# A change to a kernel

A Trainium2 kernel in raw Bass. Each change is traced through the code before it is run; then its result is given, and at the end why.

## The inputs

From the reference program:

~~~python
D_MODEL = 1024
BATCH = 1
SEQ = 256
DEPTH = 2
DEC_BATCH = 8
DEC_SEQ = 4
PAST_LEN = 256
PAGE_SIZE = 128
N_HEADS = 8
HEAD_DIM = D_MODEL // N_HEADS
IDX_HEADS = 8
IDX_DIM = 64
IDX_TOPK = 256
IDX_QBLOCK = 64
ATTN_SCALE = HEAD_DIM ** -0.5
ATTN_SPLITS = (N_HEADS * HEAD_DIM,
               2 * N_HEADS * HEAD_DIM,
               3 * N_HEADS * HEAD_DIM,
               3 * N_HEADS * HEAD_DIM + IDX_HEADS * IDX_DIM,
               3 * N_HEADS * HEAD_DIM + IDX_HEADS * IDX_DIM + IDX_DIM)
ATTN_IN = 3 * N_HEADS * HEAD_DIM + IDX_HEADS * IDX_DIM + IDX_DIM + IDX_HEADS
GM_CHUNK = 128
GM_WIDTH = D_MODEL
GM_GROUPS = 8
GM_GROUP_DIM = GM_WIDTH // GM_GROUPS
D_FF = 2816
N_EXPERTS = 8
TOP_K_EXPERTS = 2
D_FF_EXPERT = 3584
N_ATTN_LAYERS = (DEPTH + 1) // 2
N_GMLP_LAYERS = DEPTH // 2
EPS = 1e-6
NEG = -1e30
kernel_name = 'dsa_gmlp_hybrid_step'
~~~

The reference program's inputs, by name, type and shape:

~~~text
x_prompt: float32 [1, 256, 1024]
x_sample: float32 [8, 4, 1024]
cache_k: float32 [1, 20, 128, 8, 128]
cache_v: float32 [1, 20, 128, 8, 128]
cache_kidx: float32 [1, 20, 128, 64]
page_table: int32 [8, 2]
norm_mix: float32 [2, 1024]
norm_ffn: float32 [2, 1024]
attn_w_in: float32 [1, 1024, 3656]
attn_g_q: float32 [1, 128]
attn_g_k: float32 [1, 128]
attn_g_kidx: float32 [1, 64]
attn_w_out: float32 [1, 1024, 1024]
gm_w_in: float32 [1, 1024, 2048]
gm_ln_g: float32 [1, 1024]
gm_ln_b: float32 [1, 1024]
gm_w_s: float32 [1, 8, 128, 128]
gm_b_s: float32 [1, 8, 128]
gm_w_out: float32 [1, 1024, 1024]
ffn_w_gate: float32 [1, 1024, 2816]
ffn_w_up: float32 [1, 1024, 2816]
ffn_w_down: float32 [1, 2816, 1024]
moe_w_router: float32 [1, 1024, 8]
moe_w_gate: float32 [1, 8, 1024, 3584]
moe_w_up: float32 [1, 8, 1024, 3584]
moe_w_down: float32 [1, 8, 3584, 1024]
~~~

## The kernel

This version passes the check below. Parts that the changes do not touch are left out, as marked.

~~~python
# ... lines 1 to 3 stand in the diff
from concourse.alu_op_type import AluOpType as ALU
F32 = mybir.dt.float32
F32R = mybir.dt.float32r
I32 = mybir.dt.int32
ACT = mybir.ActivationFunctionType
AX = mybir.AxisListType
P = 128
D = 1024
KD = D // P
NP = 256
NSEQ, TS = 8, 4
NS = NSEQ * TS
T = NP + NS
ROWS = [P, P, NS]
H, HD = 8, 128
IH, ID = 8, 64
PAST = 256
PAGES = PAST // P
WS = PAST + TS
# ... lines 23 to 25 left out
E = 8
CH = 512
NCH = DFE // CH
SLOT = KD * CH
RING = 7
EPS = 1e-6
NEG = -1e30
MARK = -3e38
MARKED = -2e38
# ... lines 35 to 39 left out
WRING = 4
# ... lines 41 to 53 left out
class Bank:
# ... lines 55 to 57 left out
    def add(self, name, consumer):
        self.index[name] = len(self.order)
        self.order.append(consumer)
    def ap(self, name):
        return self.banks[self.index[name] % len(self.banks)]
    def full(self, name):
        return self.full_sem, self.index[name] + 1
    def freed(self, name):
        n = self.index[name]
        who = self.order[n]
        return self.freed_sem[who], self.order[:n + 1].count(who)
    def free_sem(self, name):
        return self.freed_sem[self.order[self.index[name]]]
    def room(self, engine, name):
        n = self.index[name] - len(self.banks)
        if n >= 0:
            who = self.order[n]
            engine.wait_ge(self.freed_sem[who], self.order[:n + 1].count(who))
def build(nc, a, out):
    ctx = ExitStack()
    def sem(name):
        return ctx.enter_context(nc.semaphore(name))
    def sb(name, shape, dt=F32, stack=None):
        return (stack or ctx).enter_context(nc.sbuf_tensor(name, shape, dt))
    def both(name, shape, stack=None):
# ... lines 83 to 89 stand in the diff
    iota = sb("iota", [P, P])
    epst = sb("epst", [P, 1])
    trunk = ExitStack()
    xT = sb("xT", [P, KD, T], stack=trunk)
    hT, hT_r = both("hT", [P, KD, T], trunk)
    bmask = sb("bmask", [NS, NSEQ], stack=trunk)
    rep4 = sb("rep4", [TS, NS], stack=trunk)
    gT = sb("gT", [P, 35], stack=trunk)
    rt = sb("rt", [P, T], stack=trunk)
    early = ExitStack()
    under = ExitStack()
    hE, hE_r = both("hE", [P, KD, T], under)
    under.close()
    tok = sb("tok", [P, 3, D], stack=early)
    vmask3 = sb("vmask3", [NS, TS, NSEQ], stack=early)
    vmask = sb("vmask", [NS, TS], stack=early)
    selm = sb("selm", [P, 2, NS], stack=early)
    rep32 = sb("rep32", [NS, P], stack=early)
    rep8 = sb("rep8", [IH, P], stack=early)
    small = sb("small", [35, P], stack=early)
    wi = sb("wi", [P, 2, IH], stack=early)
    wiT = sb("wiT", [IH, NS], stack=early)
    selw = sb("selw", [P, 2, NS], stack=early)
    kiT = sb("kiT", [P, T], stack=early)
    kitok = sb("kitok", [P, 3, ID], stack=early)
    sc0 = sb("sc0", [P, P], stack=early)
    sc1 = sb("sc1", [P, NP], stack=early)
    scs = sb("scs", [NS, WS], stack=early)
    m8 = sb("m8", [P, 8], stack=early)
    madd_s = sb("madd_s", [NS, PAST + NS], stack=early)
    madd_t = sb("madd_t", [NS, TS], stack=early)
    maddr = sb("maddr", [P, PAST + NS], stack=early)
# ... lines 122 to 140 stand in the diff
    rt2 = sb("rt2", [P, 2, T], stack=early)
    qkv = ExitStack()
    wde = sb("wde", [P, WRING, 1024], F32R, stack=qkv)
    qkv.close()
    KT = sb("KT", [P, 2, H, P], stack=early)
# ... lines 146 to 148 left out
    pt_i = sb("pt_i", [1, NSEQ * PAGES], I32, stack=early)
# ... lines 150 to 205 left out
    a_full, a_act, a_dve = sem("a_full"), sem("a_act"), sem("a_dve")
    b_full, b_act, b_dve = sem("b_full"), sem("b_act"), sem("b_dve")
    A = Bank(banks[0:6], a_full, {"act": a_act, "dve": a_dve})
    B = Bank(banks[6:8], b_full, {"act": b_act, "dve": b_dve})
    w_in = [sem(f"w_in{i}") for i in range(RING)]
    x_in = [sem(f"x_in{i}") for i in range(3)]
    par_in, pt_in, kip_in, gm_in, wr_in, ws_in = (sem(n) for n in
# ... lines 213 to 219 stand in the diff
    kt_free, part_used = sem("kt_free"), sem("part_used")
    stored = sem("stored")
    ln_ok, lnroot, ws_ok, wsS_ok = (sem(n) for n in ("ln_ok", "lnroot", "ws_ok", "wsS_ok"))
    mk_ok, mix_ok, ln_bad = (sem(n) for n in ("mk_ok", "mix_ok", "ln_bad"))
    moe_zero, neg_m1, ex_ok, sel_ok, items_ok = (sem(n) for n in ("moe_zero", "neg_m1", "ex_ok", "sel_ok", "items_ok"))
    d_head, d_tail, p_tail, d_used = (sem(n) for n in ("d_head", "d_tail", "p_tail", "d_used"))
    h_head, h_tail, hh_head, hh_tail = (sem(n) for n in ("h_head", "h_tail", "hh_head", "hh_tail"))
    q_head, q_tail, q_used = sem("q_head"), sem("q_tail"), sem("q_used")
    t_full, pg_full, ga_full, sc_full = (sem(n) for n in ("t_full", "pg_full", "ga_full", "sc_full"))
    heTh_ok, xgh_ok, hoh_ok, yh_ok = (sem(n) for n in ("heTh_ok", "xgh_ok", "hoh_ok", "yh_ok"))
    sg_ok, he_ok, heT_ok, xg_ok, pickT_ok, y_ok, pick_ok, sc_ok = (sem(n) for n in
        ("sg_ok", "he_ok", "heT_ok", "xg_ok", "pickT_ok", "y_ok", "pick_ok", "sc_ok"))
    NU = 6
    unit_tile = [0, 0, 1, 1, 1, 1]
# ... lines 234 to 259 stand in the diff
            A.add(("v", m, half), "act")
    for m in range(3):
        for half in range(2):
            A.add(("kt", m, half), "act")
    B.add("st", "act")
    B.add("stn", "act")
    NPG = NSEQ * PAGES
# ... lines 267 to 336 left out
        last = min(4 * i + 3, NFB - 1)
# ... lines 338 to 352 left out
    def w3(name, n=CH, k=KD, ring=ring):
        return ring[slot[name]][:, 0:k * n].rearrange("p (k f) -> p k f", k=k)
# ... lines 355 to 370 left out
    VQ0 = first_of["v", 0]
    FD0, GV0, GU0, GO0 = (first_of[t] for t in (("fd", 0, 0), ("gv", 0), ("gu", 0), ("go", 0)))
    def in_tile(n, ring=ring):
# ... lines 374 to 377 left out
        return w3(tile, width, ring=ring)[:, :, P * q:P * q + P]
# ... lines 379 to 390 left out
    def half_of(g, h, ring=ring):
# ... lines 392 to 406 left out
    x_prompt, x_sample = a["x_prompt"][0], a["x_sample"].rearrange("b t d -> (b t) d")
    n_pool = a["cache_k"].shape[1]
# ... lines 409 to 415 left out
    o_ki = (out["kidx_prompt"][0].rearrange("n s d -> (n s) d"),
# ... lines 417 to 419 left out
    def rows_of(pair, m):
        return pair[0][P * m:P * m + P, :] if m < 2 else pair[1]
    block = ctx.enter_context(nc.Block())
    @block.sync
    def _(sp):
# ... lines 425 to 439 stand in the diff
            elif name == "kiwi":
                t = tile_cols(s, SMALLW)
                sp.dma_start(t[:, :, 0:ID], cols(w_att, KI0, ID)).then_inc(got, 16)
                sp.dma_start(t[:, :, ID:2 * ID], cols(w_att, KI0, ID)).then_inc(got, 16)
                sp.dma_start(t[:, :, 2 * ID:SMALLW], cols(w_att, WI0, IH)).then_inc(got, 16)
            elif name[0] in ("q", "k", "v"):
# ... lines 446 to 454 stand in the diff
                    sp.dma_start(ring[s][:, D * j:D * j + D], src).then_inc(got, 16)
            elif name[0] == "wo":
                sp.dma_start(tile_cols(s, CH), cols(w_o, CH * name[1], CH)).then_inc(got, 16)
            elif name[0] in ("fg", "fu"):
                w = w_fg if name[0] == "fg" else w_fu
                width = min(CH, DFF - CH * name[1])
                sp.dma_start(tile_cols(s, width), cols(w, CH * name[1], width)).then_inc(got, 16)
            elif name[0] == "fd":
                _, half, part = name
                k = min(8, NFB - 8 * part)
                src = w_fd[1024 * part:1024 * part + P * k, CH * half:CH * half + CH]
                sp.dma_start(ring[s][:, 0:k * CH].rearrange("p (k f) -> p k f", k=k),
                             src.rearrange("(k p) f -> p k f", p=P)).then_inc(got, 16)
            elif name[0] in ("gv", "gu"):
                c0 = (D if name[0] == "gv" else 0) + CH * name[1]
                sp.dma_start(tile_cols(s, CH), cols(w_gi, c0, CH)).then_inc(got, 16)
            elif name[0] == "go":
                sp.dma_start(tile_cols(s, CH), cols(w_go, CH * name[1], CH)).then_inc(got, 16)
        def expert_tile(e, g, kind, c):
            s, got = expert_slot(g), w_in[expert_slot(g)]
            if kind != DOWN:
                w = a["moe_w_gate" if kind == GATE else "moe_w_up"][0]
                src = w[bass.ds(e, 1), :, CH * c:CH * c + CH].rearrange("o (k p) f -> p (o k) f", p=P)
                sp.dma_start(tile_cols(s, CH), src).then_inc(got, 16)
# ... lines 479 to 483 left out
        for g, (kind, c) in enumerate(PRO + BODY):
            if g < RING:
                sp.wait_ge(*stream[N0 + g - RING][1])
            else:
                sp.wait_ge(q_used, U0 + 2 * (g - RING + 1))
            expert_tile(c // NCH, g, kind, c % NCH)
        sp.wait_ge(items_ok, 1)
# ... lines 491 to 500 left out
    def _(pool):
        done = [0]
        def link(ins):
            done[0] += 1
            ins.then_inc(pchain, 1)
            pool.wait_ge(pchain, done[0])
# ... lines 507 to 514 left out
        select(ident[:], ALU.not_equal, 1.0, 0, [[-1, P]], 1).then_inc(const, 1)
# ... lines 516 to 526 left out
        select(rep4[:].rearrange("k (b t) -> k b t", t=TS), ALU.not_equal, 1.0, 0, [[0, NSEQ], [-1, TS]], 1)
        select(upper[:], ALU.is_ge, 0.0, -1, [[1, P]], -1)
        select(bmask[:], ALU.is_ge, 0.0, 0, [[-TS, NSEQ]], 1)
        link(select(vmask3[:], ALU.is_ge, 0.0, 0, [[-1, TS], [-TS, NSEQ]], 1))
        select(bmask[:], ALU.is_ge, 0.0, TS - 1, [[TS, NSEQ]], -1)
        select(vmask3[:], ALU.is_ge, 0.0, TS - 1, [[0, TS], [TS, NSEQ]], -1)
# ... lines 533 to 556 stand in the diff
        select(sc1[:], ALU.is_ge, NEG, P, [[-1, NP]], 1).then_inc(masked, 1)
        pool.wait_ge(*A.freed(("wst", 1)))
        select(wsT[:], ALU.is_ge, 0.0, 0, [[0, 8], [1, P]], -1).then_inc(ws_ok, 1)
        pool.wait_ge(*A.freed(("go", KD - 1)))
# ... lines 561 to 564 left out
    def _(act):
        nonlocal N_STORED
        done = [0]
        def link(ins):
            done[0] += 1
            ins.then_inc(achain, 1)
            act.wait_ge(achain, done[0])
        def copy(dst, src):
            return nc.scalar.activation(dst, src, ACT.Copy)
        def store(dst, src):
            nonlocal N_STORED
            N_STORED += 1
            act.dma_start(dst, src).then_inc(stored, 16)
        split = [0]
        def heads_before(stop):
            while split[0] < stop:
                n = split[0]
                act.wait_ge(*arrived_at[quarters[n][0]])
                ahead, first = (WRING, 0) if n < F0 else (WD, F0)
                if n >= first + ahead:
                    act.wait_ge(d_used, n - ahead + 1)
                copy(its_heads(n), in_tile(n)).then_inc(d_head, 1)
                split[0] += 1
        def h_heads(ready, seen, src=hL):
            for c in range(KD):
# ... lines 590 to 621 stand in the diff
                h, r = 2 * p + j, slice(ID * j, ID * j + ID)
# ... lines 623 to 660 stand in the diff
                act.wait_ge(*B.full(("qkn", j)))
                if j >= 2:
# ... lines 663 to 668 stand in the diff
            for m in range(3):
                r = ROWS[m]
                copy(tok[0:r, m, CH * half:CH * half + CH], A.ap(("v", m, half))[0:r, :]).then_inc(a_act, 1)
        act.wait_ge(*A.freed(("v", 2, 1)))
        for m in range(3):
            store(rows_of(o_v, m), tok[0:ROWS[m], m, :])
        for m in range(3):
            for half in range(2):
                act.wait_ge(*A.full(("kt", m, half)))
                r = ROWS[m]
                copy(ktok[0:r, m, CH * half:CH * half + CH], A.ap(("kt", m, half))[0:r, :]).then_inc(a_act, 1)
# ... lines 680 to 689 left out
        def take_kt(n):
# ... lines 691 to 693 left out
            copy(KT[:, n % 2, 0:4, :], A.ap(("ktr", n, 0))[:].rearrange("p (h s) -> p h s", h=4)).then_inc(a_act, 1)
        take_kt(0)
        for b in range(NSEQ):
# ... lines 697 to 699 left out
            if 1 <= b <= NU:
# ... lines 701 to 704 left out
                copy(PT[:, u % 2, :], A.ap(("pt", u))[:]).then_inc(a_act, 1)
# ... lines 706 to 783 left out
        for m in range(3):
            act.wait_ge(neg_m1, m + 1)
            nc.scalar.activation(ex[0:ROWS[m], m, :], lg[0:ROWS[m], m, 0:E], ACT.Exp,
                                 bias=cden[0:ROWS[m], m, 0:1]).then_inc(ex_ok, 1)
# ... lines 788 to 853 left out
    def _(dve):
        v = nc.vector
        done = [0]
        def link(ins):
            done[0] += 1
            ins.then_inc(chain, 1)
            dve.wait_ge(chain, done[0])
# ... lines 861 to 868 left out
        def h_tail_of(c):
            turned[0] += 1
            dve.wait_ge(h_head, turned[0])
            v.tensor_tensor(hL_r[:, c, :], hL[:, c, :], hT_r[:, c, :].bitcast(F32), ALU.subtract).then_inc(h_tail, 1)
        def norm(n, xt_ready, dst=None):
            if xt_ready:
                dve.wait_ge(*xt_ready)
            v.tensor_tensor(hT[:, 4:8, :], xT[:, 4:8, :], xT[:, 4:8, :], ALU.mult).then_inc(sq_dve, 1)
            dve.wait_ge(*B.freed(("ssq", n)))
            link(v.reciprocal(rt[:], rt[:]))
            for c in range(KD):
                v.scalar_tensor_tensor(out=(hT if dst is None else dst)[:, c, :], in0=xT[:, c, :],
                                       scalar=gT[:, 8 * n + c:8 * n + c + 1],
                                       in1=rt[:], op0=ALU.mult, op1=ALU.mult).then_inc(h_ready, 1)
                if dst is hL and c >= 1:
                    h_tail_of(c - 1)
            if dst is hL:
                h_tail_of(KD - 1)
# ... lines 887 to 900 stand in the diff
                h, r = 2 * p + j, slice(ID * j, ID * j + ID)
# ... lines 902 to 943 stand in the diff
                link(v.max(m8[0:NS, :], scs[:]))
                if last:
                    link(v.memset(m8[0:NS, 1:8], MARK))
                link(v.match_replace(scs[:], m8[0:NS, :], scs[:], MARK))
                yield
            dve.wait_ge(masked, 1)
            for scx in (sc0, sc1):
                for r in range(TOPK_P // 8):
                    link(v.max(m8[:], scx[:]))
                    link(v.match_replace(scx[:], m8[:], scx[:], MARK))
                    yield
            v.tensor_scalar(sc0[:], sc0[:], MARKED, NEG, ALU.is_gt, ALU.mult).then_inc(smask_ok, 1)
            v.tensor_scalar(sc1[:], sc1[:], MARKED, NEG, ALU.is_gt, ALU.mult).then_inc(smask_ok, 1)
            link(v.tensor_scalar(scs[:], scs[:], MARKED, NEG, ALU.is_gt, ALU.mult))
            link(v.tensor_tensor(scs[:, PAST:WS], scs[:, PAST:WS], madd_t[:], ALU.min))
            v.tensor_copy(madd_s[:, 0:PAST], scs[:, 0:PAST])
            link(v.tensor_scalar(scs[:, PAST:WS], scs[:, PAST:WS], NEG, None, ALU.subtract))
            own = madd_s[:, PAST:PAST + NS].rearrange("p (b t) -> p b t", t=TS)
            link(v.tensor_tensor(own, scs[:, PAST:WS].unsqueeze(1).broadcast_to([NS, NSEQ, TS]),
# ... lines 963 to 978 stand in the diff
                next(choosing, None)
        for _ in choosing:
            pass
        def softmax_in(u, rows, nh, w, bank, mask):
            half = sm[0:rows, u % 2, 0:nh * w].rearrange("p (h w) -> p h w", h=nh)
            if u >= 2:
                dve.wait_ge(*A.full(("pt", u - 2) if u - 2 < NU else ("spt", u - 2 - NU)))
            v.tensor_tensor(half, bank[0:rows, 0:nh * w].rearrange("p (h w) -> p h w", h=nh),
                            mask.unsqueeze(1).broadcast_to([rows, nh, w]), ALU.add).then_inc(a_dve, 1)
# ... lines 988 to 993 left out
        def softmax_out(u, rows, nh, w, half):
            dve.wait_ge(exp_ok, u + 1)
            link(v.reciprocal(st[0:rows, 2 * (u % 2) + 1, 4:4 + nh], st[0:rows, 2 * (u % 2) + 1, 0:nh]))
            v.tensor_tensor(half, half, st[0:rows, 2 * (u % 2) + 1, 4:4 + nh].unsqueeze(2).broadcast_to([rows, nh, w]),
                            ALU.mult).then_inc(p_ok, 1)
        def take_kt(n):
# ... lines 1000 to 1002 left out
            v.tensor_copy(KT[:, n % 2, 4:8, :], A.ap(("ktr", n, 1))[:].rearrange("p (h s) -> p h s", h=4))\
             .then_inc(a_dve, 1)
# ... lines 1005 to 1056 left out
        for m in range(3):
# ... lines 1058 to 1064 left out
            ins = v.bn_aggr(mv[0:r, m, 0:2], bn[0:r, m, :])
# ... lines 1066 to 1107 left out
        v.tensor_copy(lg[:, 0:2, 0:E], A.ap("rt")[:, 0:2 * E].rearrange("p (m e) -> p m e", m=2))
        v.tensor_copy(lg[0:NS, 2, 0:E], A.ap("rt")[0:NS, 2 * E:3 * E]).then_inc(a_dve, 1)
        dve.wait_ge(*A.freed("rt"))
        for m in range(3):
# ... lines 1112 to 1116 left out
            ins = v.tensor_scalar(sel[0:r, m, :], wk[0:r, m, 0:E], MARKED, None, ALU.is_lt)
# ... lines 1118 to 1218 left out
    def _(pe):
        mm = nc.tensor.matmul
        tr = nc.tensor.transpose
        def weights(name):
            pe.wait_ge(*arrived_at[name])
        def ssq(n):
            B.room(pe, ("ssq", n))
            pe.wait_ge(sq_act, n + 1)
            pe.wait_ge(sq_dve, n + 1)
            for c in range(KD):
                last = mm(B.ap(("ssq", n))[:, 0:T], ones[:], hT[:, c, :], start=(c == 0), stop=(c == KD - 1))
            last.then_inc(b_full, 1)
        def project(group, tile, col, ready, rhs=hT, k=KD, width=P, ncols=T):
            A.room(pe, group)
            for c in range(k):
                if ready is not None:
                    pe.wait_ge(ready[0], ready[1] + c)
                last = mm(A.ap(group)[0:width, 0:ncols], tile[:, c, col:col + width], rhs[:, c, 0:ncols],
                          start=(c == 0), stop=(c == k - 1))
            last.then_inc(a_full, 1)
# ... lines 1239 to 1244 left out
        def project_split(group, n, tails, ready=None):
# ... lines 1246 to 1254 left out
            last.then_inc(a_full, 1)
        def to_tokens(group, src, m, half, ready):
# ... lines 1257 to 1261 left out
            last.then_inc(a_full, 1)
        def project_tokens_split(name, half, n0, tails, seen=None):
            for m in range(3):
                A.room(pe, (name, m, half))
            for q in range(QU):
                pe.wait_ge(*its_tails_ready(n0 + q))
                if seen is not None:
                    pe.wait_ge(h_tail, seen + 2 * q + 2)
                w_h, w_l = its_heads(n0 + q), in_tile(n0 + q, ring_r)
                for m in range(3):
# ... lines 1272 to 1277 left out
                    if q == QU - 1:
                        last.then_inc(a_full, 1)
                read.then_inc(d_used, 1)
        start_counters(pe, q_used)
        pe.wait_ge(const, 1)
        pe.wait_ge(par_in, 16 * 8)
        tr(A.ap("par")[:, 0:35], small[:], ident[0:35, 0:35]).then_inc(a_full, 1)
        for m in range(3):
            pe.wait_ge(x_in[m], 16)
        for c in range(KD):
# ... lines 1288 to 1299 stand in the diff
        A.room(pe, "wi")
        for m in range(2):
            for c in range(KD):
                mm(A.ap("wi")[:, IH * m:IH * m + IH], hE[:, c, P * m:P * m + P], kw[:, c, 2 * ID:SMALLW],
                   start=(c == 0), stop=(c == KD - 1))
        for c in range(KD):
            last = mm(A.ap("wi")[0:IH, 64:64 + NS], kw[:, c, 2 * ID:SMALLW], hE[:, c, NP:T],
# ... lines 1307 to 1318 stand in the diff
            for j in range(4):
# ... lines 1320 to 1358 stand in the diff
            mm(B.ap(("qkn", n))[:, 0:T], ones[:], sq2[:, n % 2, :], start=True, stop=True).then_inc(b_full, 1)
        for n in range(16):
# ... lines 1361 to 1366 stand in the diff
        for m in range(3):
            for half in range(2):
                to_tokens(("kt", m, half), kT, m, half, A.freed(("qk", 15)))
        def keys_turn(n):
            weights(("kp", n // 4))
            page = ring[slot[("kp", n // 4)]][:, D * (n % 4):D * (n % 4) + D]
            for q in range(2):
# ... lines 1374 to 1377 left out
                last.then_inc(a_full, 1)
        def keys_dot(n):
            b, pg = n // 2, n % 2
# ... lines 1381 to 1386 left out
            if n == NPG - 1:
                last.then_inc(b_full, 1)
# ... lines 1389 to 1393 left out
        for b in range(NSEQ):
            if b < NU:
# ... lines 1396 to 1400 left out
                last.then_inc(a_full, 1)
# ... lines 1402 to 1661 left out
def kernel(**inputs):
# ... lines 1663 to 1666 left out
    arrays, ins, outs = {}, {}, {}
    for name in INS:
        x = np.ascontiguousarray(inputs[name])
        arrays[f"in_{name}"] = x
        ins[name] = nc.dram_tensor(f"in_{name}", x.shape, mybir.dt.from_np(x.dtype), kind="ExternalInput").ap()
    for name, shape in OUTS.items():
        outs[name] = nc.dram_tensor(f"out_{name}", shape, F32, kind="ExternalOutput").ap()
# ... lines 1674 to 1677 left out
~~~

## The check

Each version is built for the chip and then run in the instruction-level simulator with its race detector on. The run must end, and the outputs must be finite and agree with the reference within bounds. A version can fail by a data race, a semaphore race, a deadlock, NaN or inf, wrong values, a read of memory that it has not written, or a refusal by the build. The simulator fills memory that was never written with NaN and refuses most reads of bytes that still belong to an earlier tile.

## Change 1, to the kernel above

~~~diff
--- before.py
+++ after.py
@@ -1,3 +1,4 @@
+import itertools
 from contextlib import ExitStack
 import concourse.bass as bass
 from concourse import mybir
@@ -83,7 +84,19 @@
         with ExitStack() as under:
             bits12 = sb(name + "_r", shape, F32R, stack=under)
         return sb(name, shape, stack=stack), bits12
-    ring, ring_r = zip(*(both(f"ring{i}", [P, SLOT]) for i in range(RING)))
+    rings = [both(f"ring{i}", [P, SLOT]) for i in range(RING - 2)]
+    idx = ExitStack()
+    qiz = sb("qiz", [P, IH, T], stack=idx)
+    qix = sb("qix", [P, NSEQ, IH, TS], stack=idx)
+    kipT = sb("kipT", [P, NSEQ * PAGES, P], stack=idx)
+    kip = sb("kip", [P, NSEQ * PAGES, 2, ID], stack=idx)
+    kisq = sb("kisq", [P, T], stack=idx)
+    rls = sb("rls", [P, 2, WS], stack=idx)
+    selm4 = sb("selm4", [P, 2, NS, IH], stack=idx)
+    idx.close()
+    assert IH * T + NSEQ * NS + 2 * NSEQ * PAGES * P + T + 2 * WS + 2 * NS * IH <= 2 * SLOT
+    rings += [both(f"ring{i}", [P, SLOT]) for i in range(RING - 2, RING)]
+    ring, ring_r = zip(*rings)
     ident = sb("ident", [P, P])
     ones = sb("ones", [P, P])
     upper = sb("upper", [P, P])
@@ -122,19 +135,12 @@
     big = sb("big", [P, 6 * CH], stack=early)
     rl = big[:].rearrange("p (g c) -> p g c", g=6)
     ktok = big[:].rearrange("p (m c) -> p m c", m=3)
+    kieps = big[:, KD * T:KD * T + T]
+    xin = ktok
+    hN = big[:, 0:KD * T].rearrange("p (k t) -> p k t", k=KD)
     stS = big[:, 0:CH]
     stN = big[0:NS, CH:CH + H * NS]
     sPT = big[:, 2 * CH:2 * CH + 6 * P].rearrange("p (g c) -> p g c", g=2)
-    idx = ExitStack()
-    qiz = sb("qiz", [P, IH, T], stack=idx)
-    qix = sb("qix", [P, NSEQ, IH, TS], stack=idx)
-    kip = sb("kip", [P, NSEQ * PAGES, 2, ID], stack=idx)
-    kipT = sb("kipT", [P, NSEQ * PAGES, P], stack=idx)
-    kip0 = sb("kip0", [P, NSEQ * PAGES, ID], stack=idx)
-    kisq = sb("kisq", [P, T], stack=idx)
-    rls = sb("rls", [P, 2, WS], stack=idx)
-    selm4 = sb("selm4", [P, 2, NS, IH], stack=idx)
-    idx.close()
     qT = sb("qT", [P, H, T], stack=early)
     kT = sb("kT", [P, H, T], stack=early)
     sq2 = sb("sq2", [P, 2, T], stack=early)
@@ -213,7 +219,8 @@
         ("par_in", "pt_in", "kip_in", "gm_in", "wr_in", "ws_in"))
     const, zeros, chain, achain, pchain = (sem(n) for n in ("const", "zeros", "chain", "achain", "pchain"))
     sq_act, sq_dve, root, h_ready = (sem(n) for n in ("sq_act", "sq_dve", "root", "h_ready"))
-    par_ok, kisq_ok, kiroot, kiT_ok, kip2_ok = (sem(n) for n in ("par_ok", "kisq_ok", "kiroot", "kiT_ok", "kip2_ok"))
+    par_ok, kisq_ok, kiroot, kiT_ok, kip2_ok, kieps_ok = (sem(n) for n in ("par_ok", "kisq_ok", "kiroot", "kiT_ok", "kip2_ok", "kieps_ok"))
+    hg_ready = sem("hg_ready")
     score_ok, masked, smask_ok, selw_ok = (sem(n) for n in ("score_ok", "masked", "smask_ok", "selw_ok"))
     qsq, qroot, qk_ok = (sem(n) for n in ("qsq", "qroot", "qk_ok"))
     neg_ok, exp_ok, p_ok = (sem(n) for n in ("neg_ok", "exp_ok", "p_ok"))
@@ -234,26 +241,29 @@
     unit_heads = [range(0, 4), range(4, 8), range(0, 2), range(2, 4), range(4, 6), range(6, 8)]
     A.add("par", "dve")
     for c in range(KD):
-        A.add(("xt", c), "act" if c % 2 == 0 else "dve")
+        A.add(("xt", c), "dve")
     B.add(("ssq", 0), "act")
     for p in range(4):
         A.add(("qi", p), "act" if p % 2 == 0 else "dve")
     A.add("ki", "dve")
     A.add("wi", "dve")
     B.add("kissq", "act")
-    A.add("wrep", "dve")
     for q in range(4):
         A.add(("kipt", q), "act")
-    A.add("kio", "act")
-    for g in range(2):
-        A.add(("iss", g), "act")
-    A.add("isel", "dve")
-    for g in range(6):
-        A.add(("is", g), "act")
     for n in range(16):
         A.add(("qk", n), "dve")
         if n:
             B.add(("qkn", n - 1), "act")
+        if n == 0:
+            A.add("wrep", "dve")
+            A.add("kio", "act")
+            for g in range(2):
+                A.add(("iss", g), "act")
+        elif n < 4:
+            if n == 1:
+                A.add("isel", "dve")
+            for g in range(2 * n - 2, 2 * n):
+                A.add(("is", g), "act")
     B.add(("qkn", 15), "act")
     for half in range(2):
         for m in range(3):
@@ -425,15 +435,22 @@
         sp.dma_start(pt_i[0:1, :], a["page_table"].rearrange("(o b) n -> o (b n)", o=1)).then_inc(pt_in, 16)
         for m in range(1, 3):
             src = x_prompt[P * m:P * m + P, :] if m < 2 else x_sample
-            sp.dma_start(tok[0:ROWS[m], m, :], src).then_inc(x_in[m], 16)
-        pages = None
+            sp.dma_start(xin[0:ROWS[m], m, :], src).then_inc(x_in[m], 16)
         for n, (name, _) in enumerate(stream):
             if n >= RING:
                 sp.wait_ge(*stream[n - RING][1])
             if n == 1:
                 sp.wait_ge(par_in, 16 * 8)
             if n == 3:
-                sp.wait_ge(kip_in, 16 * NSEQ * PAGES)
+                sp.wait_ge(pt_in, 16)
+                for j in range(NSEQ * PAGES):
+                    pg = sp.value_load(pt_i[0:1, j:j + 1], min_val=0, max_val=n_pool - 1)
+                    sp.dma_start(kip[:, j, 0, :], a["cache_kidx"][0][bass.ds(pg, 1), :, :].rearrange("o s d -> (o s) d"))\
+                      .then_inc(kip_in, 16)
+            if n == RING - 2:
+                sp.wait_ge(*A.full(("is", 5)))
+                sp.wait_ge(*A.freed("wrep"))
+                sp.wait_ge(*A.freed("isel"))
             s, got = n % RING, w_in[n % RING]
             if name == "qi":
                 sp.dma_start(tile_cols(s, CH), cols(w_att, QI0, CH)).then_inc(got, 16)
@@ -446,9 +463,6 @@
                 c0 = {"q": Q0, "k": K0, "v": V0}[name[0]] + CH * name[1]
                 sp.dma_start(tile_cols(s, CH), cols(w_att, c0, CH)).then_inc(got, 16)
             elif name[0] in ("kp", "vp"):
-                if pages is None:
-                    sp.wait_ge(pt_in, 16)
-                    pages = True
                 for j in range(2 * PAGES):
                     pg = sp.value_load(pt_i[0:1, 4 * name[1] + j:4 * name[1] + j + 1], min_val=0, max_val=n_pool - 1)
                     src = cache[name[0]][bass.ds(pg, 1), :, :].rearrange("o s c -> (o s) c")
@@ -533,24 +547,17 @@
         nc.gpsimd.iota(iota[:], [[1, P]], base=0, channel_multiplier=0,
                        allow_small_or_imprecise_dtypes=True).then_inc(const, 1)
         pool.wait_ge(kip_in, 16 * NSEQ * PAGES)
-        for j in range(2):
-            last = nc.gpsimd.tensor_copy(kip[:, :, j, :], kip0[:, :, :])
-        last.then_inc(kip2_ok, 1)
+        nc.gpsimd.tensor_copy(kip[:, :, 1, :], kip[:, :, 0, :]).then_inc(kip2_ok, 1)
         def tail_of(n):
             pool.wait_ge(d_head, n + 1)
             nc.gpsimd.tensor_tensor(in_tile(n, ring_r), in_tile(n), its_heads(n).bitcast(F32), ALU.subtract)\
               .then_inc(p_tail, 1)
-        pool.wait_ge(*A.full("wi"))
-        for c in range(KD):
-            pool.wait_ge(h_head, c + 1)
-            nc.gpsimd.tensor_tensor(hE_r[:, c, :], hE[:, c, :], hT_r[:, c, :].bitcast(F32), ALU.subtract)\
-              .then_inc(h_tail, 1)
-        for n in range(7):
+        for n in range(13):
             tail_of(n)
         pool.wait_ge(score_ok, 2)
         select(sc0[:], ALU.is_ge, NEG, 0, [[-1, P]], 1)
         select(sc1[:], ALU.is_ge, NEG, P, [[-1, NP]], 1).then_inc(masked, 1)
-        for n in range(7, VQ0):
+        for n in range(13, VQ0):
             tail_of(n)
         pool.wait_ge(smask_ok, 2)
         select(sc0[:], ALU.is_ge, NEG, 0, [[-1, P]], 1)
@@ -590,32 +597,25 @@
                 act.wait_ge(ready, seen + c + 1)
                 copy(hT_r[:, c, :], src[:, c, :]).then_inc(h_head, 1)
         start_counters(act, pickT_ok)
-        act.dma_start(tok[:, 0, :], x_prompt[0:P, :]).then_inc(x_in[0], 16)
+        act.dma_start(xin[:, 0, :], x_prompt[0:P, :]).then_inc(x_in[0], 16)
         for r, w in enumerate((a["norm_mix"][0], a["norm_ffn"][0], a["norm_mix"][1], a["norm_ffn"][1])):
             act.dma_start(small[8 * r:8 * r + 8, :], w.rearrange("(c p) -> c p", p=P)).then_inc(par_in, 16)
         act.dma_start(small[32:33, :], a["attn_g_q"]).then_inc(par_in, 16)
         act.dma_start(small[33:34, :], a["attn_g_k"]).then_inc(par_in, 16)
         act.dma_start(small[34:35, 0:ID], a["attn_g_kidx"]).then_inc(par_in, 16)
         act.dma_start(small[34:35, ID:P], a["attn_g_kidx"]).then_inc(par_in, 16)
-        act.wait_ge(pt_in, 16)
-        for j in range(NSEQ * PAGES):
-            pg = act.value_load(pt_i[0:1, j:j + 1], min_val=0, max_val=n_pool - 1)
-            act.dma_start(kip0[:, j, :], a["cache_kidx"][0][bass.ds(pg, 1), :, :].rearrange("o s d -> (o s) d"))\
-               .then_inc(kip_in, 16)
         def squares_and_root(n, xt_ready):
             act.wait_ge(*xt_ready)
             nc.scalar.activation(hT[:, 0:4, :], xT[:, 0:4, :], ACT.Square).then_inc(sq_act, 1)
             act.wait_ge(*B.full(("ssq", n)))
             nc.scalar.activation(rt[:], B.ap(("ssq", n))[:, 0:T], ACT.Sqrt, bias=epst[:, 0:1], scale=1.0 / D)\
               .then_inc(b_act, 1)
-        for c in range(0, KD, 2):
-            act.wait_ge(*A.full(("xt", c)))
-            copy(xT[:, c, :], A.ap(("xt", c))[:, 0:T]).then_inc(a_act, 1)
-        act.wait_ge(const, 1)
-        act.wait_ge(*A.freed(("xt", KD - 2)))
-        squares_and_root(0, A.freed(("xt", KD - 1)))
+        act.wait_ge(*A.freed(("xt", 3)))
+        nc.scalar.activation(hT[:, 0:4, :], xT[:, 0:4, :], ACT.Square)
+        act.wait_ge(*A.freed(("xt", KD - 1)))
+        nc.scalar.activation(hT[:, 4:8, :], xT[:, 4:8, :], ACT.Square).then_inc(sq_act, 1)
         act.wait_ge(zeros, 1)
-        for p in (0, 2):
+        def take_qi(p):
             act.wait_ge(*A.full(("qi", p)))
             bank = A.ap(("qi", p))
             for j in range(2):
@@ -623,38 +623,45 @@
                 copy(qiz[r, h, :], bank[r, 0:T])
                 last = copy(qix[r, :, h, :], bank[r, NP:T].rearrange("p (b t) -> p b t", t=TS))
             last.then_inc(a_act, 1)
+        take_qi(0)
+        act.wait_ge(*B.full(("ssq", 0)))
+        nc.scalar.activation(rt[:], B.ap(("ssq", 0))[:, 0:T], ACT.Sqrt, bias=epst[:, 0:1], scale=1.0 / D)\
+          .then_inc(b_act, 1)
+        take_qi(2)
+        act.wait_ge(sq_dve, 1)
+        h_heads(h_ready, 0, hN)
+        heads_before(2)
         act.wait_ge(*A.full("ki"))
         nc.scalar.activation(kisq[:], A.ap("ki")[:, 0:T], ACT.Square).then_inc(kisq_ok, 1)
         act.wait_ge(*B.full("kissq"))
-        act.wait_ge(h_ready, KD)
-        nc.scalar.activation(rt[:], B.ap("kissq")[:, 0:T], ACT.Sqrt, bias=epst[:, 0:1], scale=1.0 / P)\
-          .then_inc(b_act, 1)
+        nc.scalar.activation(rt[:], B.ap("kissq")[:, 0:T], ACT.Sqrt, scale=1.0 / P).then_inc(b_act, 1)
+        heads_before(3)
         for q in range(4):
             act.wait_ge(*A.full(("kipt", q)))
             copy(kipT[:, 4 * q:4 * q + 4, :], A.ap(("kipt", q))[:].rearrange("p (a s) -> p a s", a=4)).then_inc(a_act, 1)
-        act.wait_ge(*A.full("kio"))
-        kio = A.ap("kio")[:, 0:3 * P].rearrange("p (m d) -> p m d", m=3)
-        copy(kitok[:, 0:2, :], kio[:, 0:2, 0:ID])
-        copy(kitok[0:NS, 2, :], kio[0:NS, 2, 0:ID]).then_inc(a_act, 1)
-        act.wait_ge(*A.freed("kio"))
-        for m in range(3):
-            store(rows_of(o_ki, m), kitok[0:ROWS[m], m, :])
-        for g in range(2):
-            act.wait_ge(*A.full(("iss", g)))
-            nc.scalar.activation(rls[:, g, :], A.ap(("iss", g))[:, 0:WS], ACT.Relu, scale=ID ** -0.5).then_inc(a_act, 1)
-        h_heads(h_ready, 0, hE)
-        act.wait_ge(*A.full("isel"))
-        for g in range(6):
-            if g < WRING:
-                heads_before(g + 1)
-            act.wait_ge(*A.full(("is", g)))
-            nc.scalar.activation(rl[:, g, :], A.ap(("is", g))[:], ACT.Relu, scale=ID ** -0.5).then_inc(a_act, 1)
+        def take_indexer(n):
+            if n == 0:
+                act.wait_ge(*A.full("kio"))
+                kio = A.ap("kio")[:, 0:3 * P].rearrange("p (m d) -> p m d", m=3)
+                copy(kitok[:, 0:2, :], kio[:, 0:2, 0:ID])
+                copy(kitok[0:NS, 2, :], kio[0:NS, 2, 0:ID]).then_inc(a_act, 1)
+                for g in range(2):
+                    act.wait_ge(*A.full(("iss", g)))
+                    nc.scalar.activation(rls[:, g, :], A.ap(("iss", g))[:, 0:WS], ACT.Relu, scale=ID ** -0.5)\
+                      .then_inc(a_act, 1)
+            else:
+                act.wait_ge(h_tail, KD)
+                for g in range(2 * n - 2, 2 * n):
+                    act.wait_ge(*A.full(("is", g)))
+                    nc.scalar.activation(rl[:, g, :], A.ap(("is", g))[:], ACT.Relu, scale=ID ** -0.5).then_inc(a_act, 1)
         for n in range(17):
             if n < 16:
                 act.wait_ge(*A.full(("qk", n)))
                 if n >= 2:
                     act.wait_ge(*B.full(("qkn", n - 2)))
                 nc.scalar.activation(sq2[:, n % 2, :], A.ap(("qk", n))[:, 0:T], ACT.Square).then_inc(qsq, 1)
+                if n < 4:
+                    take_indexer(n)
                 heads_before(n + 1 + WRING)
             if n >= 1:
                 j = n - 1
@@ -663,6 +670,10 @@
                     act.wait_ge(*A.freed(("qk", j - 2)))
                 nc.scalar.activation(rt2[:, j % 2, :], B.ap(("qkn", j))[:, 0:T], ACT.Sqrt, bias=epst[:, 0:1],
                                      scale=1.0 / HD).then_inc(b_act, 1)
+            if n == 4:
+                act.wait_ge(*A.freed("kio"))
+                for m in range(3):
+                    store(rows_of(o_ki, m), kitok[0:ROWS[m], m, :])
         heads_before(F0)
         act.wait_ge(*A.full(("v", 2, 1)))
         for half in range(2):
@@ -887,14 +898,22 @@
         start_counters(dve, sc_ok, y_ok)
         dve.wait_ge(*A.full("par"))
         v.tensor_copy(gT[:], A.ap("par")[:, 0:35]).then_inc(a_dve, 1)
-        for c in range(1, KD, 2):
+        for c in range(KD):
             dve.wait_ge(*A.full(("xt", c)))
+            if c == 0:
+                dve.wait_ge(*A.freed("par"))
+            v.tensor_scalar(hE[:, c, :], A.ap(("xt", c))[:, 0:T], gT[:, c:c + 1], None, ALU.mult).then_inc(hg_ready, 1)
             v.tensor_copy(xT[:, c, :], A.ap(("xt", c))[:, 0:T]).then_inc(a_dve, 1)
-        dve.wait_ge(*A.freed(("xt", KD - 1)))
-        dve.wait_ge(*A.full(("xt", KD - 1)))
-        norm(0, A.freed(("xt", KD - 2)), hE)
+        dve.wait_ge(const, 2)
+        link(v.tensor_reduce(selm[:], selm4[:], AX.X, ALU.add))
+        link(v.tensor_reduce(vmask[:], vmask3[:], AX.X, ALU.add))
+        link(v.tensor_scalar(madd_t[:], vmask[:], 1.0, -NEG, ALU.subtract, ALU.mult))
+        dve.wait_ge(sq_act, 1)
+        link(v.tensor_tensor(hT[:, 0:4, :], hT[:, 0:4, :], hT[:, 4:8, :], ALU.add))
+        link(v.tensor_tensor(hT[:, 0:2, :], hT[:, 0:2, :], hT[:, 2:4, :], ALU.add))
+        v.tensor_tensor(hT[:, 0, :], hT[:, 0, :], hT[:, 1, :], ALU.add).then_inc(sq_dve, 1)
         dve.wait_ge(zeros, 1)
-        for p in (1, 3):
+        def take_qi(p):
             dve.wait_ge(*A.full(("qi", p)))
             bank = A.ap(("qi", p))
             for j in range(2):
@@ -902,42 +921,58 @@
                 v.tensor_copy(qiz[r, h, :], bank[r, 0:T])
                 last = v.tensor_copy(qix[r, :, h, :], bank[r, NP:T].rearrange("p (b t) -> p b t", t=TS))
             last.then_inc(a_dve, 1)
+        take_qi(1)
+        dve.wait_ge(*B.freed(("ssq", 0)))
+        v.scalar_tensor_tensor(out=kieps[:], in0=rt[:], scalar=EPS * P, in1=rt[:], op0=ALU.mult, op1=ALU.mult)\
+         .then_inc(kieps_ok, 1)
+        dve.wait_ge(kieps_ok, 1)
+        link(v.reciprocal(rt[:], rt[:]))
+        for c in range(KD):
+            v.tensor_tensor(hN[:, c, :], hE[:, c, :], rt[:], ALU.mult).then_inc(h_ready, 1)
+        take_qi(3)
         dve.wait_ge(*B.freed("kissq"))
         link(v.reciprocal(rt[:], rt[:]))
         v.scalar_tensor_tensor(out=kiT[:], in0=A.ap("ki")[:, 0:T], scalar=gT[:, 34:35], in1=rt[:],
                                op0=ALU.mult, op1=ALU.mult).then_inc(a_dve, 1)
         dve.wait_ge(*A.full("wi"))
+        for c in range(KD):
+            dve.wait_ge(h_head, c + 1)
+            v.tensor_tensor(hE_r[:, c, :], hN[:, c, :], hT_r[:, c, :].bitcast(F32), ALU.subtract).then_inc(h_tail, 1)
         v.tensor_scalar(wi[:], A.ap("wi")[:, 0:2 * IH].rearrange("p (m h) -> p m h", m=2), IH ** -0.5, None, ALU.mult)
         v.tensor_scalar(wiT[:], A.ap("wi")[0:IH, 64:64 + NS], IH ** -0.5, None, ALU.mult).then_inc(a_dve, 1)
-        dve.wait_ge(const, 2)
-        link(v.tensor_reduce(selm[:], selm4[:], AX.X, ALU.add))
-        link(v.tensor_reduce(vmask[:], vmask3[:], AX.X, ALU.add))
-        dve.wait_ge(*A.full("wrep"))
-        v.tensor_tensor(selw[:, 0, :], selm[:, 0, :], A.ap("wrep")[:, 0:NS], ALU.mult)
-        v.tensor_tensor(selw[:, 1, :], selm[:, 1, :], A.ap("wrep")[:, 0:NS], ALU.mult).then_inc(a_dve, 1)
-        dve.wait_ge(*A.full("isel"))
-        v.tensor_copy(scs[:], A.ap("isel")[0:NS, 0:WS]).then_inc(a_dve, 1)
-        dve.wait_ge(*A.freed("isel"))
-        link(v.tensor_tensor(scs[:, PAST:WS], scs[:, PAST:WS], vmask[:], ALU.mult))
-        link(v.tensor_scalar(madd_t[:], vmask[:], 1.0, -NEG, ALU.subtract, ALU.mult))
-        link(v.tensor_tensor(scs[:, PAST:WS], scs[:, PAST:WS], madd_t[:], ALU.add))
-        for i, scx in ((0, sc0), (1, sc1)):
-            w = P * (i + 1)
-            per = CH // w
-            for h in range(IH):
-                g, j = (h // per, h % per) if i == 0 else (2 + h // per, h % per)
-                if j == 0:
-                    dve.wait_ge(*A.freed(("is", g)))
-                src = rl[:, g, w * j:w * j + w]
-                if h == 0:
-                    ins = v.tensor_scalar(scx[:], src, wi[:, i, h:h + 1], None, ALU.mult)
-                else:
-                    ins = v.scalar_tensor_tensor(out=scx[:], in0=src, scalar=wi[:, i, h:h + 1], in1=scx[:],
-                                                 op0=ALU.mult, op1=ALU.add)
-                if h == IH - 1:
-                    ins.then_inc(score_ok, 1)
-                else:
-                    link(ins)
+        dve.wait_ge(*A.freed("wi"))
+        def take_indexer(n):
+            if n == 0:
+                dve.wait_ge(*A.full("wrep"))
+                v.tensor_tensor(selw[:, 0, :], selm[:, 0, :], A.ap("wrep")[:, 0:NS], ALU.mult)
+                v.tensor_tensor(selw[:, 1, :], selm[:, 1, :], A.ap("wrep")[:, 0:NS], ALU.mult).then_inc(a_dve, 1)
+            elif n == 1:
+                dve.wait_ge(*A.full("isel"))
+                v.tensor_copy(scs[:], A.ap("isel")[0:NS, 0:WS]).then_inc(a_dve, 1)
+                dve.wait_ge(*A.freed("isel"))
+                link(v.tensor_tensor(scs[:, PAST:WS], scs[:, PAST:WS], vmask[:], ALU.mult))
+                link(v.tensor_tensor(scs[:, PAST:WS], scs[:, PAST:WS], madd_t[:], ALU.add))
+        def scores():
+            for i, scx in ((0, sc0), (1, sc1)):
+                w = P * (i + 1)
+                per = CH // w
+                for h in range(IH):
+                    g, j = (h // per, h % per) if i == 0 else (2 + h // per, h % per)
+                    if j == 0:
+                        dve.wait_ge(*A.freed(("is", g)))
+                    src = rl[:, g, w * j:w * j + w]
+                    if h == 0:
+                        ins = v.tensor_scalar(scx[:], src, wi[:, i, h:h + 1], None, ALU.mult)
+                    else:
+                        ins = v.scalar_tensor_tensor(out=scx[:], in0=src, scalar=wi[:, i, h:h + 1], in1=scx[:],
+                                                     op0=ALU.mult, op1=ALU.add)
+                    if h == IH - 1:
+                        ins.then_inc(score_ok, 1)
+                        dve.wait_ge(score_ok, i + 1)
+                    else:
+                        link(ins)
+                    if h % 2:
+                        yield
         def rounds():
             for r in range(TOPK_S // 8 + 1):
                 last = r == TOPK_S // 8
@@ -963,16 +998,20 @@
                                  bmask[:].unsqueeze(2).broadcast_to([NS, NSEQ, TS]), ALU.mult))
             v.tensor_scalar(madd_s[:, PAST:PAST + NS], madd_s[:, PAST:PAST + NS], NEG, None, ALU.add).then_inc(mk_ok, 1)
             yield
-        choosing = rounds()
+        choosing = itertools.chain(scores(), rounds())
+        take_indexer(0)
         for n in range(16):
             dve.wait_ge(*B.freed(("qkn", n)))
             link(v.reciprocal(rt2[:, n % 2, :], rt2[:, n % 2, :]))
             dst, g = (qT, 32) if n < 8 else (kT, 33)
             v.scalar_tensor_tensor(out=dst[:, n % 8, :], in0=A.ap(("qk", n))[:, 0:T], scalar=gT[:, g:g + 1],
                                    in1=rt2[:, n % 2, :], op0=ALU.mult, op1=ALU.mult).then_inc(a_dve, 1)
+            if n == 0:
+                take_indexer(1)
             if n + WRING >= VQ0:
                 tails_before(n + 1 + WRING)
-            next(choosing, None)
+            if n >= 3:
+                next(choosing, None)
         for n in range(VQ0 + WRING, F0):
             tails_before(n + 1)
             for _ in range(3):
@@ -1288,12 +1327,15 @@
             A.room(pe, ("xt", c))
             for m in range(3):
                 r = ROWS[m]
-                last = tr(A.ap(("xt", c))[:, P * m:P * m + r], tok[0:r, m, P * c:P * c + P], ident[0:r, 0:r])
+                last = tr(A.ap(("xt", c))[:, P * m:P * m + r], xin[0:r, m, P * c:P * c + P], ident[0:r, 0:r])
             last.then_inc(a_full, 1)
-        ssq(0)
         weights("qi")
         for p in range(4):
-            project(("qi", p), w3("qi"), P * p, (h_ready, 1) if p == 0 else None, hE)
+            project(("qi", p), w3("qi"), P * p, (hg_ready, 1) if p == 0 else None, hE)
+            if p == 1:
+                B.room(pe, ("ssq", 0))
+                pe.wait_ge(sq_dve, 1)
+                mm(B.ap(("ssq", 0))[:, 0:T], ones[:], hT[:, 0, :], start=True, stop=True).then_inc(b_full, 1)
         weights("kiwi")
         kw = w3("kiwi", SMALLW)
         project("ki", kw, 0, None, hE)
@@ -1307,12 +1349,10 @@
                       start=(c == 0), stop=(c == KD - 1))
         last.then_inc(a_full, 1)
         B.room(pe, "kissq")
+        pe.wait_ge(kieps_ok, 1)
+        mm(B.ap("kissq")[:, 0:T], ident[:], kieps[:], start=True, stop=False)
         pe.wait_ge(kisq_ok, 1)
-        mm(B.ap("kissq")[:, 0:T], ones[:], kisq[:], start=True, stop=True).then_inc(b_full, 1)
-        A.room(pe, "wrep")
-        pe.wait_ge(*A.freed("wi"))
-        pe.wait_ge(const, 2)
-        mm(A.ap("wrep")[:, 0:NS], rep8[:], wiT[:], start=True, stop=True).then_inc(a_full, 1)
+        mm(B.ap("kissq")[:, 0:T], ones[:], kisq[:], start=False, stop=True).then_inc(b_full, 1)
         pe.wait_ge(kip2_ok, 1)
         for q in range(4):
             A.room(pe, ("kipt", q))
@@ -1320,39 +1360,48 @@
                 last = tr(A.ap(("kipt", q))[:, P * j:P * j + P],
                           kip[:, 4 * q + j, :, :].rearrange("p a d -> p (a d)"), ident[:])
             last.then_inc(a_full, 1)
-        A.room(pe, "kio")
-        pe.wait_ge(*A.freed("ki"))
-        for m in range(3):
-            last = tr(A.ap("kio")[0:ROWS[m], P * m:P * m + P], kiT[:, P * m:P * m + ROWS[m]], ident[:])
-        last.then_inc(a_full, 1)
-        pe.wait_ge(*A.freed(("qi", 2)))
-        pe.wait_ge(*A.freed(("qi", 3)))
-        for g in range(2):
-            A.room(pe, ("iss", g))
-            for j in range(4):
-                b = 4 * g + j
-                rows = A.ap(("iss", g))[NS * j:NS * j + NS, :]
-                q = qix[:, b, :, :].rearrange("p h t -> p (h t)")
-                pe.wait_ge(*A.freed(("kipt", b // 2)))
-                mm(rows[:, 0:PAST], q, kipT[:, 2 * b:2 * b + 2, :].rearrange("p a s -> p (a s)"), start=True, stop=True)
-                last = mm(rows[:, PAST:WS], q, kiT[:, NP + TS * b:NP + TS * b + TS], start=True, stop=True)
-            last.then_inc(a_full, 1)
-        A.room(pe, "isel")
-        pe.wait_ge(*A.freed("wrep"))
-        for g in range(2):
-            pe.wait_ge(*A.freed(("iss", g)))
-            last = mm(A.ap("isel")[0:NS, 0:WS], selw[:, g, :], rls[:, g, :], start=(g == 0), stop=(g == 1))
-        last.then_inc(a_full, 1)
-        for g in range(6):
-            A.room(pe, ("is", g))
-            i = 0 if g < 2 else 1
-            w = P * (i + 1)
-            per = CH // w
-            for j in range(per):
-                h = (g if i == 0 else g - 2) * per + j
-                last = mm(A.ap(("is", g))[:, w * j:w * j + w], qiz[:, h, P * i:P * i + P], kiT[:, 0:w],
-                          start=True, stop=True)
-            last.then_inc(a_full, 1)
+        def indexer(n):
+            if n == 0:
+                A.room(pe, "wrep")
+                pe.wait_ge(*A.freed("wi"))
+                pe.wait_ge(const, 2)
+                mm(A.ap("wrep")[:, 0:NS], rep8[:], wiT[:], start=True, stop=True).then_inc(a_full, 1)
+                A.room(pe, "kio")
+                pe.wait_ge(*A.freed("ki"))
+                for m in range(3):
+                    last = tr(A.ap("kio")[0:ROWS[m], P * m:P * m + P], kiT[:, P * m:P * m + ROWS[m]], ident[:])
+                last.then_inc(a_full, 1)
+                pe.wait_ge(*A.freed(("qi", 2)))
+                pe.wait_ge(*A.freed(("qi", 3)))
+                for g in range(2):
+                    A.room(pe, ("iss", g))
+                    for j in range(4):
+                        b = 4 * g + j
+                        rows = A.ap(("iss", g))[NS * j:NS * j + NS, :]
+                        q = qix[:, b, :, :].rearrange("p h t -> p (h t)")
+                        pe.wait_ge(*A.freed(("kipt", b // 2)))
+                        mm(rows[:, 0:PAST], q, kipT[:, 2 * b:2 * b + 2, :].rearrange("p a s -> p (a s)"),
+                           start=True, stop=True)
+                        last = mm(rows[:, PAST:WS], q, kiT[:, NP + TS * b:NP + TS * b + TS], start=True, stop=True)
+                    last.then_inc(a_full, 1)
+                return
+            if n == 1:
+                A.room(pe, "isel")
+                pe.wait_ge(*A.freed("wrep"))
+                for g in range(2):
+                    pe.wait_ge(*A.freed(("iss", g)))
+                    last = mm(A.ap("isel")[0:NS, 0:WS], selw[:, g, :], rls[:, g, :], start=(g == 0), stop=(g == 1))
+                last.then_inc(a_full, 1)
+            for g in range(2 * n - 2, 2 * n):
+                A.room(pe, ("is", g))
+                i = 0 if g < 2 else 1
+                w = P * (i + 1)
+                per = CH // w
+                for j in range(per):
+                    h = (g if i == 0 else g - 2) * per + j
+                    last = mm(A.ap(("is", g))[:, w * j:w * j + w], qiz[:, h, P * i:P * i + P], kiT[:, 0:w],
+                              start=True, stop=True)
+                last.then_inc(a_full, 1)
         def head_ssq(n):
             B.room(pe, ("qkn", n))
             pe.wait_ge(qsq, n + 1)
@@ -1361,6 +1410,8 @@
             project_split(("qk", n), n, hE_r, 1 if n == 0 else None)
             if n:
                 head_ssq(n - 1)
+            if n < 4:
+                indexer(n)
         head_ssq(15)
         for half in range(2):
             project_tokens_split("v", half, VQ0 + QU * half, hE_r)
~~~

### Trace

1. The diff in order.
- `itertools` import.
- `ring5` and `ring6` share bytes with `qiz, qix, kipT, kip, kisq, rls, selm4`; `kip0` goes.
- Inside `big`: `kieps`, `xin`, `hN`.
- New semaphores `kieps_ok`, `hg_ready`.
- A order: all `xt` go to dve; `wrep, kio, iss, isel, is` move between the `qk` groups.
- sync: `xin` loads, `kip` page loads at n == 3, waits at n == 5.
- Pool: one `kip` copy, 13 tails before the score wait, no `hE_r` loop.
- ACT: squares, `take_qi`, `take_indexer`, a later `o_ki` store.
- DVE: `hE` from x·g, folded squares, `kieps`, `hN`, `hE_r` tails, `take_indexer`, `scores()`.
- PE: `xin` transposes, one `ssq` matmul, `kieps` matmul, `indexer(n)`.

2. Does the shared space fit? Floats per partition: `qiz` 2304, `qix` 256, `kipT` 2048, `kip` 2048, `kisq` 288, `rls` 520, `selm4` 512. The sum is 7976 against 2·4096 = 8192. It fits, and the assert has the same terms.

3. May ring5 be refilled too early? Stream 5 waits `A.full(("is", 5))`, `A.freed("wrep")` and `A.freed("isel")`. The last readers of `qiz` and the PE side of `rls` come no later than `is5`, which is issued after `isel`. `selm4` is read by a reduction ahead of the `wrep` read on DVE. These waits cover the reads.

4. Does `hE` clash with an input load? `hE` lies at the start of the bytes of `tok` (9216 of 12288 bytes). The inputs now land in `xin`, in `big`, so DVE can write `hE[:, c, :]` while transposes still read inputs. `hN` covers floats 0..2303 of `big`, `kieps` 2304..2591, over `xin`. DVE has waited `A.full(("xt", 7))` before either write, and PE retires transposes in order. Closed.

5. Does `rl` overwrite `hN` too soon? `act.wait_ge(h_tail, KD)` stands before the first `rl` write, and those tails are DVE's last reads of `hN`. ACT's own reads, `h_heads(h_ready, 0, hN)`, raise `h_head`, which each of those tails waits for, so the same wait covers them. `kieps` is read before `kissq` is full, which ACT has awaited. Closed.

6. Is the key normalisation still right? `ki` is now computed from x·g without the token factor. `kieps` = EPS·128·rt²; adding it through `ident` and scaling by 1/128 gives mean(ki²) + EPS·rt², which is the needed square scaled by rt². The quotient is the normalised key. Query and `wi` scales are positive per token and leave the top-k order alone. Values hold.

7. A order by index: par 0, xt 1..8, qi 9..12, ki 13, wi 14, kipt 15..18, qk0 19, wrep 20, kio 21, iss0 22, iss1 23, qk1 24, isel 25, is0 26, is1 27, qk2 28. PE issues `project_split` then `indexer(n)`, giving the same order, so `a_full` counts match.

8. Do the releases on DVE match too? `freed` counts entries of the consumer in A order. For dve: par 1, xt 9, qi1 10, qi3 11, ki 12, wi 13, qk0 14, wrep 15, qk1 16, isel 17. DVE itself runs: `gT` copy 1, `xt` 9, `take_qi(1)` 10, `take_qi(3)` 11, `kiT` 12, `wiT` 13, then `take_indexer(0)` before the loop, so wrep is 14. The loop's qk0 is 15, then isel 16, qk1 17. The orders differ: `A.freed("wrep")` means `a_dve >= 15`, which needs qk0's DVE read as well.

9. Does that harm data? `isel` has index 25 and room from index 19, bank 1, qk0's bank. Its room wait is `a_dve >= 14`, met by wrep alone. The following `pe.wait_ge(*A.freed("wrep"))` asks 15, so qk0 is in fact read first. No overwrite occurs, but PE stops until DVE has consumed qk0.

10. What must happen for DVE to consume qk0? At n = 0 it does `dve.wait_ge(*B.freed(("qkn", 0)))`. B order is ssq 1, kissq 2, qkn0 3, so `b_act >= 3`. That increment is ACT's `rt2` Sqrt for j = 0, in loop trip n = 1.

11. ACT's trip n = 1: waits `A.full(("qk", 1))`, met since PE issues qk1 before `indexer(1)` (room index 18, kipt3, freed earlier by ACT). It squares, then `if n < 4: take_indexer(n)` comes ahead of `if n >= 1: j = n - 1`. `take_indexer(1)` waits `A.full(("is", 0))`, that is `a_full >= 27`.

12. Who raises `a_full` to 27? PE, in `indexer(1)`, after `isel`. PE stands in front of `isel` at `a_dve >= 15`. So:
- PE waits for DVE's qk0 read, `a_dve` stuck at 14;
- DVE waits `b_act >= 3`, stuck at 2;
- ACT waits `a_full >= 27`, stuck at 25 (through qk1).
Each engine's next instructions sit behind its wait.

13. Could another increment free one of them? `a_dve` rises only on DVE, whose queue is halted at the loop's first wait. `b_act` for qkn0 is behind `take_indexer(1)`. `a_full` is raised only by PE. Pool's tails touch `p_tail` only, and sync touches input counts. The cycle does not close by luck. Correct counting would not help either: isel takes qk0's bank, whose true release also needs ACT's j = 0 Sqrt.

14. Does the run reach this point? The starting phase: ACT's squares wait xt releases, DVE's fold waits `sq_act` 1, PE's ssq follows `sq_dve` 1, ACT's `take_qi(0)` waits for `zeros` and qi0. `kissq` waits `kieps_ok` and `kisq_ok`, both supplied. Sync's `kip` pages need `par_in` and `pt_in`; quarter 4 of the heads (q1, stream 3) arrives without `is5`. In trip 0 ACT waits kio, iss0, iss1, whose rooms are kipt0..kipt2. `wrep` waits `freed("wi")` = 13, reached. Nothing stops earlier on the printed lines.

15. Pool's 13 tails: tail 12 needs head 13 at ACT's n = 8, while `masked` is awaited by `rounds()` only after eight `scores()` steps, n = 3..10. No second cycle is seen there.

16. Weighing: space, aliases and arithmetic hold. The wait cycle of steps 9 to 12 is met on every schedule, before any output is complete. The forecast is a deadlock among PE, DVE and ACT at qk1/isel.

Verdict before the run: it deadlocks (chance of passing: 4 in 100).

### Result

The version deadlocked.

~~~text
DeadlockException: Deadlock detected!
simulate(): machine quiescent with 20 timeline(s) still parked — deadlock:
  core 0 I-1232: parked on SemWait { wait: SyncWait { sync_type: semaphore, id: 163, ant_name: Some("d_head"), wait_mode: sem_ge_imm, wait_value: Some(6), wait_reg: None }, receive_overhead_ns: 35 }
  core 0 I-1359: parked on SemWait { wait: SyncWait { sync_type: semaphore, id: 100, ant_name: Some("a_full"), wait_mode: sem_ge_imm, wait_value: Some(27), wait_reg: None }, receive_overhead_ns: 8 }
  core 0 I-2822: parked on SemWait { wait: SyncWait { sync_type: semaphore, id: 104, ant_name: Some("b_act"), wait_mode: sem_ge_imm, wait_value: Some(3), wait_reg: None }, receive_overhead_ns: 7 }
[cut]
~~~

## Trying a fix

Steps 9 to 12 name it: a_full 27 is ACT's is0 wait, b_act 3 DVE's qk0 wait. ACT must take Sqrt before take_indexer, which also clears is3 on qk1's bank. DVE must follow A order, else freed("isel") = 17 halts DVE at its own 16.

~~~diff
--- before.py
+++ after.py
@@ -661,6 +661,4 @@
                     act.wait_ge(*B.full(("qkn", n - 2)))
                 nc.scalar.activation(sq2[:, n % 2, :], A.ap(("qk", n))[:, 0:T], ACT.Square).then_inc(qsq, 1)
-                if n < 4:
-                    take_indexer(n)
                 heads_before(n + 1 + WRING)
             if n >= 1:
@@ -671,4 +669,6 @@
                 nc.scalar.activation(rt2[:, j % 2, :], B.ap(("qkn", j))[:, 0:T], ACT.Sqrt, bias=epst[:, 0:1],
                                      scale=1.0 / HD).then_inc(b_act, 1)
+            if n < 4:
+                take_indexer(n)
             if n == 4:
                 act.wait_ge(*A.freed("kio"))
@@ -1000,5 +1000,4 @@
             yield
         choosing = itertools.chain(scores(), rounds())
-        take_indexer(0)
         for n in range(16):
             dve.wait_ge(*B.freed(("qkn", n)))
@@ -1007,6 +1006,6 @@
             v.scalar_tensor_tensor(out=dst[:, n % 8, :], in0=A.ap(("qk", n))[:, 0:T], scalar=gT[:, g:g + 1],
                                    in1=rt2[:, n % 2, :], op0=ALU.mult, op1=ALU.mult).then_inc(a_dve, 1)
-            if n == 0:
-                take_indexer(1)
+            if n < 2:
+                take_indexer(n)
             if n + WRING >= VQ0:
                 tails_before(n + 1 + WRING)
~~~

PE issues qkn0 before isel, so ACT's Sqrt and DVE's qk0 read need nothing behind them. DVE then releases qk0, wrep, qk1, isel as 14 to 17, as A counts. For is3, the qk1 read needs only qkn1, issued earlier. Earlier heads need d_used n + 1, already supplied by qk n. Stream 5 still opens after is5, before head 12. A hidden race in the new aliases, or a rounding shift in the top-k choice, remains the main risk. Chance of passing: 85 in 100.

The patched version passed the check.

The run confirms in the simulator, not on a chip, that the four hunks together end the deadlock; none was tested alone. They cure it and keep the interleaving. Given up: ACT's indexer work ahead of the Sqrt, DVE's `wrep` read ahead of `qk0`, and DVE's `isel` read ahead of `qk1`. Registering and issuing `wrep` before `qk0` would have matched DVE's count for `wrep` and `qk0` too, but would not have been enough: `is0` would then take `qk0`'s bank, and ACT would still wait for `is0` ahead of the Sqrt. "before head 12" guesses at the left-out stream list. "needs only qkn1" is short: DVE's wait is for ACT's Sqrt of it.

## Why change 1 failed

The rule comes from the code: each engine waits in program order, and `freed` counts entries in A's order. So no engine may issue or wait for a bank's next group, or wait for a group that PE issues after it, ahead of work that the release of the bank's previous holder needs. Here ACT waited for `is0`, which PE issues after `isel`, the next group in `qk0`'s bank. Before the change A listed the whole indexer ahead of `qk0`, and every engine ran it before the loop. A chip would hang as well. The Trainium skill's page on debugging hangs names an unsatisfiable set of semaphore waits as a usual cause.

The trace in hindsight. The forecast was right, and by the real cause. Steps 8 to 12 decided it and hold. Step 8 did not note that DVE's own `A.freed("isel")` wait could then never pass. Step 13's remark that a correct count alone would still hang also holds. Step 14's "(q1, stream 3)" rested on the left-out stream list, but the printed waits show that the run got past trip 0. The pass of the patched version supports steps 2 to 6 and 15 in the simulator, as it keeps the lines they rest on, apart from the places of `take_indexer` on ACT and DVE.

To carry over. When bank groups are interleaved into another loop, compare the registered order with each consumer's actual release order, and follow the bank's previous holder to the instruction that frees it, checking that no engine waits for the new group, or for one issued behind it, ahead of that instruction or of the work it needs.
